# A change to a kernel

A Trainium2 kernel in raw Bass. Each change is traced through the code before it is run; then its result is given, and at the end why.

## The inputs

From the reference program:

~~~python
D_MODEL = 1024
BATCH = 1
SEQ = 128
DEPTH = 2
DEC_BATCH = 1
DEC_SEQ = 512
PAST_LEN = 128
GRID_W = 64
N_MIXERS = 2
N_DA = (DEPTH + 1) // 2
N_MLA = DEPTH // 2
DA_HEADS = 8
DA_HEAD_DIM = 64
DA_V_DIM = 2 * DA_HEAD_DIM
MLA_HEADS = 16
MLA_Q_LORA = 512
MLA_KV_LORA = 256
MLA_NOPE = 64
MLA_ROPE = 32
MLA_QK_DIM = MLA_NOPE + MLA_ROPE
MLA_V_DIM = 64
PEER_HEADS = 8
PEER_N_KEYS = 128
PEER_N_EXPERTS = PEER_N_KEYS * PEER_N_KEYS
PEER_KEY_DIM = 256
PEER_HALF = PEER_KEY_DIM // 2
PEER_TOPK = 16
Q_BLOCK = 128
TOK_BLOCK = 128
ROPE_BASE = 10000.0
EPS = 1e-6
kernel_name = "hybrid_diffattn_mla_peer_prefix_dit_step"
~~~

The reference program's inputs, by name, type and shape:

~~~text
x_prompt: float32 [1, 128, 1024]
x_sample: float32 [1, 512, 1024]
cache_da_k: float32 [1, 1, 128, 16, 64]
cache_da_v: float32 [1, 1, 128, 8, 128]
cache_mla_ckv: float32 [1, 1, 128, 256]
cache_mla_kpe: float32 [1, 1, 128, 32]
c: float32 [1, 1024]
c_ctx: float32 [1024]
norm1: float32 [2, 1024]
norm2: float32 [2, 1024]
ada_w: float32 [2, 1024, 6144]
ada_b: float32 [2, 6144]
da_wq: float32 [1, 1024, 1024]
da_wk: float32 [1, 1024, 1024]
da_wv: float32 [1, 1024, 1024]
da_wo: float32 [1, 1024, 1024]
da_q_norm: float32 [1, 64]
da_k_norm: float32 [1, 64]
da_lq1: float32 [1, 64]
da_lk1: float32 [1, 64]
da_lq2: float32 [1, 64]
da_lk2: float32 [1, 64]
da_subln: float32 [1, 128]
mla_wdq: float32 [1, 1024, 512]
mla_qa_norm: float32 [1, 512]
mla_wuq: float32 [1, 512, 1536]
mla_wdkv: float32 [1, 1024, 288]
mla_kv_norm: float32 [1, 256]
mla_wukv: float32 [1, 256, 2048]
mla_q_norm: float32 [1, 96]
mla_k_norm: float32 [1, 96]
mla_wo: float32 [1, 1024, 1024]
peer_wq: float32 [2, 1024, 2048]
peer_keys: float32 [2, 8, 2, 128, 128]
peer_u: float32 [2, 16384, 1024]
peer_v: float32 [2, 16384, 1024]
~~~

## The kernel

This version passes the check below. Parts that the changes do not touch are left out, as marked.

~~~python
from contextlib import ExitStack
import numpy as np
import concourse.bass as bass
from concourse import mybir
F32 = mybir.dt.float32
F32R = mybir.dt.float32r
U32 = mybir.dt.uint32
F16 = mybir.dt.float16
ALU = mybir.AluOpType
ACT = mybir.ActivationFunctionType
AX = mybir.AxisListType.X
P = 128
D = 1024
DC = D // P
TS, TP, TC = 512, 128, 128
T = TS + TP
TK = T + TC
SEG = ((0, 0, TS), (1, TS, T))
EPS = 1e-6
HDA, DDA, VDA = 8, 64, 128
HM, DN, DR, DV = 16, 64, 32, 64
DQ = DN + DR
GH = HM // 2
# ... lines 24 to 26 left out
NE = 2
NG = 2 * NE
GROUPS = NK // NG
TB = T // P
BT = 24
# ... lines 32 to 36 left out
N_FIRST, N_MID, N_LATE = 4, 16, 24
# ... lines 38 to 42 left out
def mixed(nc, cst, inp, outs, g_dram, x_dram):
    es = ExitStack()
    sems = {}
    def sem(name):
        if name not in sems:
            sems[name] = es.enter_context(nc.semaphore(name))
        return sems[name]
    def sb(stack, name, shape, dt=F32):
        return stack.enter_context(nc.sbuf_tensor(name, shape, dt))
    xT = sb(es, "xT", [P, DC, T])
    hT = sb(es, "hT", [P, DC, T])
    mod = sb(es, "mod", [P, 2, 48, 2])
    ada_b = sb(es, "ada_b", [P, 2, 48])
    c_in = sb(es, "c_in", [P, DC, 2])
    c_silu = sb(es, "c_silu", [P, DC, 2])
    norms = sb(es, "norms", [P, 4, DC])
    gains = sb(es, "gains", [P, 16])
    lam = sb(es, "lam", [P, 8])
    consts = sb(es, "consts", [P, 4, P])
    ind = sb(es, "ind", [P, 3, 8, 16])
    iota = sb(es, "iota", [P, P])
    rsq = sb(es, "rsq", [P, 3, TB, 16])
    eps = sb(es, "eps", [P, 1])
    small = sb(es, "small", [P, 64])
    ring = sb(es, "ring", [P, SLOTS, 4096])
    ps = es.enter_context(nc.psum_tensor("ps", [P, 8, 512], F32))
    ones, ident, rot_da, rot_pe = (consts[:, k, :] for k in range(4))
    def bank2(b, n=T, p=P):
        return ps[0:p, b:b + 2, :].rearrange("p a n -> p (a n)")[:, 0:n]
    def product(e, out, lhsT, rhs, start, stop):
        n = rhs.shape[-1]
        e.matmul(out[:, 0:512], lhsT, rhs[:, 0:512], start=start, stop=stop)
        return e.matmul(out[:, 512:n], lhsT, rhs[:, 512:n], start=start, stop=stop)
    def chunk_in(e, j):
        e.wait_ge(sem(f"chunk_in{j % SLOTS}"), 16 * (j // SLOTS + 1))
    def load_chunk(sp, ring, j, read):
        if j - SLOTS in read:
            sp.wait_ge(*read[j - SLOTS])
        sp.dma_start(ring[:, j % SLOTS, :], inp["wts"][j]).then_inc(sem(f"chunk_in{j % SLOTS}"), 16)
    def mod_rows(pe, out, w):
        for dc in range(DC):
            mm = pe.matmul(out, c_silu[:, dc, :], w[:, dc, :], start=dc == 0, stop=dc == DC - 1)
        return mm
    def mod_turn(pe, out, rows):
        for nb in range(rows.shape[-1] // P):
            mm = pe.transpose(out[:, 2 * nb:2 * nb + 2], rows[:, nb * P:(nb + 1) * P], ident[0:2, 0:2])
# ... lines 89 to 92 left out
    def scale_norm(v, l, half):
        m = mod[:, l, 24 * half + 8:24 * half + 16, :]
        return v.scalar_tensor_tensor(m, m, 1.0, norms[:, 2 * half + l, :].unsqueeze(2).to_broadcast([P, DC, 2]),
                                      ALU.add, ALU.mult)
    def modulation(ring, lam_in, indT, mrow):
        with nc.Block() as block:
# ... lines 99 to 127 left out
            def _(act):
# ... lines 129 to 131 left out
                act.activation(lam[:, 0:2], lam[:, 0:2], ACT.Exp).then_inc(sem("silu"), 1)
                for j in range(N_FIRST):
# ... lines 134 to 136 left out
                    act.copy(mrow[:, j % 2, :], ps[0:2, 4 + j % 2, :]).then_inc(sem("ada_row"), 1)
            @block.vector
            def _(v):
# ... lines 140 to 145 left out
                v.tensor_reduce(lam[:, 0:1], lam_in[:, 0, :], AX, ALU.add).then_inc(s, 1)
                v.tensor_reduce(lam[:, 1:2], lam_in[:, 2, :], AX, ALU.add).then_inc(s, 1)
# ... lines 148 to 157 left out
    def norm(l, half, sq):
        n = f"norm{half}_"
        on_act = (0, 1, 2, 3, 4, 6)
        with nc.Block() as block:
            @block.scalar
            def _(act):
                for k in on_act:
                    act.activation(sq[:, k, :], xT[:, k, :], ACT.Square).then_inc(sem(n + "sq"), 1)
                act.wait_ge(sem(n + "mm"), 1)
                act.activation(small[:, 0:TB], ps[:, 0:TB, 0], ACT.Sqrt, bias=eps[:], scale=1.0 / D).then_inc(sem(n + "sd"), 1)
            @block.tensor
            def _(pe):
                for j in range(4):
                    pe.wait_ge(sem(n + "pair"), j + 1)
# ... lines 172 to 174 left out
                mm.then_inc(sem(n + "mm"), 1)
# ... lines 176 to 181 left out
            def _(v):
# ... lines 183 to 186 left out
                for j in range(4):
                    v.wait_ge(sem(n + "sq"), (2, 4, 5, 6)[j])
                    v.tensor_tensor(sq[:, 2 * j, :], sq[:, 2 * j, :], sq[:, 2 * j + 1, :], ALU.add).then_inc(sem(n + "pair"), 1)
                v.wait_ge(sem(n + "sd"), 1)
                v.reciprocal(small[:, 8:8 + TB], small[:, 0:TB]).then_inc(r, 1)
    def normed(v, l, half):
        for k in range(DC):
            for c, a, b in SEG:
                v.scalar_tensor_tensor(hT[:, k, a:b], xT[:, k, a:b], mod[:, l, 24 * half + 8 + k, c:c + 1],
                                       bank2(6)[:, a:b], ALU.mult, ALU.mult).then_inc(sem(f"norm{half}_v"), 1)
    def shifted(act, l, half):
        for k in range(DC):
            for c, a, b in SEG:
                act.wait_ge(sem(f"norm{half}_v"), 4 + 2 * k + c)
                act.activation(hT[:, k, a:b], hT[:, k, a:b], ACT.Identity, bias=mod[:, l, 24 * half + k, c:c + 1])\
                   .then_inc(sem(f"norm{half}_h"), 1)
    def diff_qkv(ring, indT, qT, kT, V, rsq, cos, sin, scr, abuf):
# ... lines 204 to 206 left out
        with nc.Block() as block:
            @block.sync
            def _(sp):
                sp.dma_start(cos[:], inp["cos_da"]).then_inc(sem("da_in"), 16)
                sp.dma_start(sin[:], inp["sin_da"]).then_inc(sem("da_in"), 16)
                sp.dma_start(V[:, 5, :], inp["cache_v"]).then_inc(sem("da_in"), 16)
                sp.dma_start(kT[:, :, T:TK], inp["cache_k"]).then_inc(sem("da_in"), 16)
# ... lines 214 to 220 left out
                sp.dma_start(outs["da_v"], V[:, 4, :]).then_inc(sem("stored"), 16)
                sp.wait_ge(sem("k_v"), 8)
                sp.dma_start(outs["da_k"], kT[:, :, TS:T]).then_inc(sem("stored"), 16)
            @block.tensor
            def _(pe):
                def column_sums(m):
                    pe.wait_ge(sem("ad_acc"), 2 * DC * (m + 1))
                    for nb in range(2):
                        for c in range(2):
                            at = 256 + 4 * (m // 2) + 2 * nb + c
# ... lines 231 to 239 left out
                def values(i):
                    c, tb = divmod(i, 5)
                    if tb == 0:
                        chunk_in(pe, J_WV + c)
                    if i >= 4:
                        pe.wait_ge(sem("v_copied"), i - 3)
                    w = ring[:, (J_WV + c) % SLOTS, :].rearrange("p (c n) -> p c n", c=DC)
                    for dc in range(DC):
                        mm = pe.matmul(ps[:, V_BANKS[i % 4], :], hT[:, dc, tb * P:(tb + 1) * P], w[:, dc, :],
                                       start=dc == 0, stop=dc == DC - 1)
                    mm.then_inc(sem("v_mm"), 1)
# ... lines 251 to 287 left out
            def _(act):
                def swap(i):
# ... lines 290 to 292 left out
                    for b in range(4):
                        half, other = slice(32 * b, 32 * b + 32), slice(32 * (b ^ 1), 32 * (b ^ 1) + 32)
                        last = act.copy(turned[half, :], (qT, kT)[i // 8][other, i % 8, 0:T])
                        last.then_inc(sem("swapped"), 1)
# ... lines 297 to 314 left out
                act.activation(sd_k, bank2(4, T, 16), ACT.Sqrt, bias=eps[0:16], scale=1.0 / DDA).then_inc(sem("sd_a"), 1)
                for i in range(10):
                    c, tb = divmod(i, 5)
                    act.wait_ge(sem("v_mm"), i + 1)
                    act.copy(V[:, tb, c * 512:(c + 1) * 512], ps[:, V_BANKS[i % 4], :]).then_inc(sem("v_copied"), 1)
# ... lines 320 to 326 left out
            def _(v):
# ... lines 328 to 341 left out
                def rotated(i):
                    r, t = sem("rot_v"), (qT, kT)[i // 8][:, i % 8, 0:T]
# ... lines 344 to 362 left out
                v.reciprocal(rsq[:, 0], ps[:, 5, 256:256 + 16 * TB].rearrange("p (b h) -> p b h", h=16)).then_inc(sem("rs_v"), 1)
                v.wait_ge(sem("rs_v"), 2)
                v.tensor_scalar(rsq[:, 1], rsq[:, 0], -DDA ** -0.5, None, ALU.mult).then_inc(sem("rs_v"), 1)
                v.tensor_scalar(rsq[:, 2], rsq[:, 0], DDA ** -0.5, None, ALU.mult).then_inc(sem("rs_v"), 1)
# ... lines 367 to 380 left out
    def diff_attention(qT, kT, V, rsq, oT, pr, pT, zall):
        items = [(hd, qb) for hd in range(HDA) for qb in range(TB)]
        def width(qb):
            return T if qb < 4 else TP
        with nc.Block() as block:
# ... lines 386 to 389 left out
            def _(pe):
                def scores(w):
                    hd, qb = items[w]
                    for c in range(2):
                        q = qT[64 * c:64 * c + 64, hd, qb * P:(qb + 1) * P]
                        k = kT[64 * c:64 * c + 64, hd, :]
                        if w:
                            pe.wait_ge(sem("da_exp"), 2 * (w - 1) + c + 1)
                        if qb < 4:
                            pe.matmul(ps[:, 2 * c, :], q, k[:, 0:TS], start=True, stop=True)
                            mm = pe.matmul(ps[:, 2 * c + 1, 0:TC], q, k[:, T:TK], start=True, stop=True)
                        else:
                            mm = pe.matmul(ps[:, 2 * c, 0:TP], q, k[:, TS:T], start=True, stop=True)
                        mm.then_inc(sem("da_s"), 1)
                def turns(w):
                    hd, qb = items[w]
                    blocks = (0, 1, 2, 3, 5) if qb < 4 else (4,)
                    pe.wait_ge(sem("da_w"), 7 * (w + 1) + (4 if w + 1 < len(items) else 0))
                    if w >= 1:
                        pe.wait_ge(sem("da_pT"), w)
                    for k in range(len(blocks)):
                        mm = pe.transpose(bank2(4)[:, k * P:(k + 1) * P], pr[:, w % 3, 0, k * P:(k + 1) * P], ident)
                    mm.then_inc(sem("da_t"), 1)
                def values(w):
                    hd, qb = items[w]
                    blocks = (0, 1, 2, 3, 5) if qb < 4 else (4,)
                    pe.wait_ge(sem("da_pT"), w + 1)
                    if w >= 2:
                        pe.wait_ge(sem("da_o"), w - 1)
                    for k, kb in enumerate(blocks):
                        mm = pe.matmul(ps[:, 6 + w % 2, 0:P], V[:, kb, hd * P:(hd + 1) * P], pT[:, w % 2, k * P:(k + 1) * P],
                                       start=k == 0, stop=k == len(blocks) - 1)
                    mm.then_inc(sem("da_pv"), 1)
# ... lines 423 to 430 left out
            def _(v):
                s = sem("da_w")
                M = len(items)
                def z_(w):
                    return small[:, 16 * (w % 2):16 * (w % 2) + 16]
                def at(w, k):
# ... lines 437 to 439 left out
                def maxima(w):
                    hd, qb = items[w]
                    n, z = width(qb), z_(w)
                    for c in range(2):
                        v.wait_ge(sem("da_s"), 2 * w + c + 1)
                        v.tensor_reduce(z[:, c:c + 1], bank2(2 * c, n), AX, ALU.max).then_inc(s, 1)
                        v.wait_ge(s, at(w, 2 * c + 1))
                        v.tensor_scalar(z[:, 2 + c:3 + c], z[:, c:c + 1], rsq[:, 1, qb, 2 * hd + c:2 * hd + c + 1],
                                        None, ALU.mult).then_inc(s, 1)
                def weights(w):
                    hd, qb = items[w]
                    n, z = width(qb), z_(w)
                    v.wait_ge(sem("da_exp"), 2 * w + 2)
                    v.reciprocal(z[:, 7:8], z[:, 5:6]).then_inc(s, 1)
                    v.wait_ge(s, at(w, 5))
                    v.scalar_tensor_tensor(z[:, 8:9], z[:, 7:8], lam[:, 4:5], zall[:, qb, hd:hd + 1], ALU.mult, ALU.mult).then_inc(s, 1)
                    p0, p1 = pr[:, w % 3, 0, 0:n], pr[:, w % 3, 1, 0:n]
                    v.wait_ge(s, at(w, 6))
                    v.scalar_tensor_tensor(p0, p1, z[:, 8:9], p0, ALU.mult, ALU.add).then_inc(s, 1)
# ... lines 459 to 464 left out
            def _(act):
                def exps(w):
                    hd, qb = items[w]
                    n = width(qb)
                    z = small[:, 16 * (w % 2):16 * (w % 2) + 16]
                    if w >= 3:
                        act.wait_ge(sem("da_t"), w - 2)
                    for c in range(2):
                        act.wait_ge(sem("da_w"), 2 * c + 2 if w == 0 else 7 * w - 1 + 2 * c)
                        act.activation(pr[:, w % 3, c, 0:n], bank2(2 * c, n), ACT.Exp, bias=z[:, 2 + c:3 + c],
                                       scale=rsq[:, 2, qb, 2 * hd + c:2 * hd + c + 1],
                                       accum_out=z[:, 5:6] if c else zall[:, qb, hd:hd + 1]).then_inc(sem("da_exp"), 1)
                def copies(w):
                    hd, qb = items[w]
                    n = width(qb)
                    act.wait_ge(sem("da_t"), w + 1)
                    if w >= 2:
                        act.wait_ge(sem("da_pv"), w - 1)
                    act.copy(pT[:, w % 2, 0:n], bank2(4, n)).then_inc(sem("da_pT"), 1)
                def results(w):
                    hd, qb = items[w]
                    act.wait_ge(sem("da_pv"), w + 1)
                    act.copy(oT[:, hd, qb * P:(qb + 1) * P], ps[:, 6 + w % 2, 0:P]).then_inc(sem("da_o"), 1)
# ... lines 488 to 494 left out
    def diff_out(ring, oT, zall, j0, nxt, sq, rinv, hi, lo, wh, wl):
# ... lines 496 to 498 left out
        with nc.Block() as block:
# ... lines 500 to 505 left out
            def _(pe):
                def spread(h):
                    if h >= 2:
                        pe.wait_ge(sem("sub_v"), h - 1)
                    for tb in range(TB):
                        at = tb * HDA + h
                        mm = pe.matmul(bank2(4 + 2 * (h % 2))[:, tb * P:(tb + 1) * P], rinv[:, at:at + 1].to_broadcast([P, P]),
                                       ident, start=True, stop=True)
                    mm.then_inc(sem("sub_bc"), 1)
                for h in range(HDA):
                    pe.wait_ge(sem("sub_sq"), h + 1)
                    for tb in range(TB):
                        at = tb * HDA + h
# ... lines 519 to 537 left out
                    mm.then_inc(sem(n + "mm"), 1)
            @block.scalar
            def _(act):
                def round_w(nb):
# ... lines 542 to 545 left out
                        act.wait_ge(sem(n + "mm"), nb - 1)
                    w = ring[:, j % SLOTS, :].rearrange("p (c n) -> p c n", c=DC)
                    act.copy(wh[:, nb % 2], w[:, :, (nb % 4) * P:(nb % 4 + 1) * P]).then_inc(sem(n + "wh"), 1)
                for h in range(HDA):
                    if h >= 2:
                        act.wait_ge(sem("sub_mm"), h - 1)
                    act.activation(sq[:, h % 2, :], oT[:, h, :], ACT.Square).then_inc(sem("sub_sq"), 1)
# ... lines 553 to 556 left out
                for h in range(HDA):
                    act.wait_ge(sem("sub_v"), h + 1)
                    act.copy(hi[:, h, :], oT[:, h, :]).then_inc(sem(n + "oh"), 1)
# ... lines 560 to 562 left out
            def _(v):
# ... lines 564 to 569 left out
                def scaled(h):
                    v.wait_ge(sem("sub_bc"), h + 1)
                    v.scalar_tensor_tensor(oT[:, h, :], oT[:, h, :], gains[:, 2:3], bank2(4 + 2 * (h % 2)),
                                           ALU.mult, ALU.mult).then_inc(sem("sub_v"), 1)
                def rest_o(h):
                    v.wait_ge(sem(n + "oh"), h + 1)
                    v.tensor_tensor(lo[:, h, :], oT[:, h, :], hi[:, h, :].bitcast(F32), ALU.subtract).then_inc(sem(n + "ol"), 1)
# ... lines 577 to 591 left out
                    v.wait_ge(sem(n + "mm"), nb + 1)
# ... lines 593 to 598 left out
    def out_product(l, ring, oT, j0, nxt, hi, lo, wh, wl):
        n = "wo_"
        parts = ((0, 0, 320), (0, 320, TS), (1, TS, T))
        with nc.Block() as block:
# ... lines 603 to 621 left out
                    mm.then_inc(sem(n + "mm"), 1)
            @block.scalar
            def _(act):
                def round_w(nb):
# ... lines 626 to 629 left out
                        act.wait_ge(sem(n + "mm"), nb - 1)
                    w = ring[:, j % SLOTS, :].rearrange("p (c n) -> p c n", c=DC)
                    act.copy(wh[:, nb % 2], w[:, :, (nb % 4) * P:(nb % 4 + 1) * P]).then_inc(sem(n + "wh"), 1)
                round_w(0)
                for c in range(DC):
                    act.copy(hi[:, c, :], oT[:, c, :]).then_inc(sem(n + "oh"), 1)
# ... lines 636 to 638 left out
            def _(v):
# ... lines 640 to 646 left out
                for c in range(DC):
                    v.wait_ge(sem(n + "oh"), c + 1)
                    v.tensor_tensor(lo[:, c, :], oT[:, c, :], hi[:, c, :].bitcast(F32), ALU.subtract).then_inc(sem(n + "ol"), 1)
                rest_w(1)
                for nb in range(DC):
                    v.wait_ge(sem(n + "mm"), nb + 1)
# ... lines 653 to 658 left out
    def mla_compress(ring, cqT, ckvT, kpeT, kpe_sq, kpe_rot, cq_ms, cos, sin, scr, abuf, acc):
# ... lines 660 to 662 left out
        with nc.Block() as block:
            @block.sync
            def _(sp):
                sp.dma_start(cos[:], inp["cos_mla"]).then_inc(sem("mla_in"), 16)
                sp.dma_start(sin[:], inp["sin_mla"]).then_inc(sem("mla_in"), 16)
                sp.dma_start(ckvT[:, :, T:TK], inp["cache_ckv"]).then_inc(sem("mla_in"), 16)
                sp.dma_start(kpeT[:, T:TK], inp["cache_kpe"]).then_inc(sem("mla_in"), 16)
# ... lines 670 to 674 left out
                sp.dma_start(outs["ckv"], ckvT[:, :, TS:T]).then_inc(sem("stored"), 16)
                sp.wait_ge(sem("cmp_a"), 5)
                sp.dma_start(outs["kpe"], kpeT[:, TS:T]).then_inc(sem("stored"), 16)
# ... lines 678 to 680 left out
            def _(pe):
# ... lines 682 to 686 left out
                def column_sums(m):
                    pe.wait_ge(sem("ad_acc"), 2 * DC * (m + 1))
                    for nb in range(2):
                        for c in range(2):
                            at = 256 + 4 * ((m - N_MID) // 2) + 2 * nb + c
# ... lines 692 to 694 left out
                for i, (which, nb) in enumerate(parts):
# ... lines 696 to 710 left out
                    if i == 4:
                        pe.wait_ge(sem("kpe_a"), 1)
                        pe.wait_ge(sem("cmp_sd"), 1)
                        product(pe, bank2(6, TK, DR), rot_pe[0:DR, 0:DR], kpe_rot[:], True, True).then_inc(sem("kpe_mm"), 1)
# ... lines 715 to 721 left out
            def _(act):
                shifted(act, 1, 0)
                for i, (which, nb) in enumerate(parts):
                    act.wait_ge(sem("cmp_mm"), i + 1)
                    src = bank2(2 * (i % 2))
                    if i == 2:
                        act.copy(kpeT[:, 0:T], bank2(0, T, DR)).then_inc(sem("cmp_a"), 1)
# ... lines 729 to 733 left out
                        act.activation(scr[:, 3, :], bank2(6), ACT.Sqrt, bias=eps[:], scale=1.0 / KL).then_inc(sem("cmp_sd"), 1)
                        continue
                    dst = cqT[:, nb, :] if which == "q" else ckvT[:, nb, 0:T]
                    g = 3 + nb if which == "q" else 7 + nb
                    act.activation(dst, src, ACT.Identity, scale=gains[:, g:g + 1]).then_inc(sem("cmp_a"), 1)
# ... lines 739 to 752 left out
            def _(v):
# ... lines 754 to 779 left out
                v.tensor_tensor(turned, bank2(6, TK, DR), sin[0:DR, :], ALU.mult).then_inc(s, 1)
# ... lines 781 to 795 left out
    def mla_heads(g, ring, indT, cqT, ckvT, kpe_sq, kpe_rot, cq_ms, qT, kT, V, rsq, cos, sin, scr, xk, qp, turns):
# ... lines 797 to 801 left out
        items = [("rope", 0), ("rope", 1)] + [("k", b) for b in range(4)] + [("q", b) for b in range(4)]
        evicted = [2, 4, 7, 10, 13, 16, 19, 22, 25, 28]
        steps = [0, 1, 2, "turn0", 3, "turn1", 4, 5, 6, 7, 8, 9]
        slot = {step: 2 * (k % 2) for k, step in enumerate(steps)}
        cols = lambda kind: TK if kind == "k" else T
        with nc.Block() as block:
# ... lines 808 to 810 left out
                    load_chunk(sp, ring, J_GROUP + 3, {J_GROUP: (sem(n + "mm"), 10)})
                else:
                    load_chunk(sp, ring, J_WO1, {})
                    load_chunk(sp, ring, J_WO1 + 1, {J_GROUP + 2: (sem(n + "mm"), 10)})
            @block.tensor
            def _(pe):
# ... lines 817 to 829 left out
                def spread(h):
# ... lines 831 to 835 left out
                    product(pe, bank2(6, TK, DQ), indT[:, 1, h, 0:DQ], scr[0:16, 0, :], True, True).then_inc(sem(n + "bc"), 1)
                def values(i):
                    if i < 4:
                        pe.wait_ge(sem(n + "a"), 25 if i < 2 else 28)
                    else:
                        pe.wait_ge(sem(n + "vc"), i - 3)
                    for c in range(2):
                        mm = pe.matmul(ps[:, i % 4, :], ckvT[:, c, i * P:(i + 1) * P], wv[:, c], start=c == 0, stop=c == 1)
                    mm.then_inc(sem(n + "vm"), 1)
# ... lines 845 to 847 left out
                for k, i in enumerate(steps):
                    at = slot[i]
                    if k >= 2:
                        free(k)
                    if not isinstance(i, int):
                        b = int(i[-1])
                        pe.wait_ge(sem(n + "a"), evicted[b])
                        product(pe, bank2(at), rot_pe, qp[:, b, :], True, True).then_inc(sem(n + "rot"), 1)
# ... lines 856 to 866 left out
                    mm.then_inc(sem(n + "mm"), 1)
# ... lines 868 to 877 left out
                values(2)
                pe.wait_ge(sem(n + "sd"), 2)
                for tb in range(TB):
                    mm = pe.transpose(ps[:, 4, tb * 16:(tb + 1) * 16], scr[0:16, 1, tb * P:(tb + 1) * P], ident[0:16, 0:16])
                mm.then_inc(sem(n + "sdT"), 1)
                spread(7)
                for i in range(3, 6):
                    values(i)
            @block.scalar
            def _(act):
                act.copy(kT[DN:DQ, :, :], kpe_rot[:].unsqueeze(1).to_broadcast([DR, GH, TK])).then_inc(sem(n + "kpe"), 1)
                for i, (kind, b) in enumerate(items):
                    m, at = cols(kind), slot[i]
                    act.wait_ge(sem(n + "mm"), i + 1)
                    if kind == "rope":
                        act.activation(qp[:, b, :], bank2(at), ACT.Identity, scale=gains[:, 12:13]).then_inc(sem(n + "a"), 1)
                    else:
                        t, col = (qT, 9) if kind == "q" else (kT, 10)
                        for c in range(2):
                            act.activation(t[0:DN, 2 * b + c, 0:m], bank2(at, m)[DN * c:DN * (c + 1)], ACT.Identity,
# ... lines 898 to 900 left out
                    act.activation(xk[:, i % 2, 0:m], bank2(at, m), ACT.Square).then_inc(sem(n + "a"), 1)
                    if i == 6:
                        act.wait_ge(sem(n + "sq"), 6)
                        act.activation(scr[0:16, 0, :], bank2(6, TK, 16), ACT.Sqrt, bias=eps[0:16], scale=1.0 / DQ)\
                           .then_inc(sem(n + "sd"), 1)
                act.wait_ge(sem(n + "sq"), 11)
                act.activation(scr[0:16, 1, 0:T], bank2(4, T, 16), ACT.Sqrt, scale=1.0 / DQ).then_inc(sem(n + "sd"), 1)
                for i in range(6):
                    act.wait_ge(sem(n + "vm"), i + 1)
                    act.copy(V[:, i, :], ps[:, i % 4, :]).then_inc(sem(n + "vc"), 1)
            @block.vector
            def _(v):
                w = sem(n + "w")
                for b in range(2):
                    turned, at = turns[:, b, :], slot[f"turn{b}"]
                    v.wait_ge(sem(n + "rot"), b + 1)
                    v.tensor_tensor(turned, bank2(at), sin[:, 0:T], ALU.mult).then_inc(sem(n + "turned"), 1)
                    v.tensor_tensor(qp[:, b, :], qp[:, b, :], cos[:, 0:T], ALU.mult).then_inc(w, 1)
                    v.wait_ge(w, 5 * b + 1)
                    v.wait_ge(sem(n + "turned"), b + 1)
                    for j in range(4):
                        v.tensor_tensor(qT[DN:DQ, 4 * b + j, :], qp[DR * j:DR * (j + 1), b, :],
                                        turned[DR * j:DR * (j + 1)], ALU.add).then_inc(w, 1)
                v.wait_ge(sem(n + "sd"), 1)
                v.reciprocal(scr[0:16, 0, :], scr[0:16, 0, :]).then_inc(sem(n + "rs"), 1)
                for h in range(GH):
                    v.wait_ge(sem(n + "bc"), h + 1)
                    v.tensor_tensor(kT[0:DQ, h, :], kT[0:DQ, h, :], bank2(6, TK, DQ), ALU.mult).then_inc(sem(n + "k"), 1)
                v.wait_ge(sem(n + "sdT"), 1)
                v.reciprocal(rsq[:, 0], ps[:, 4, 0:16 * TB].rearrange("p (b h) -> p b h", h=16)).then_inc(w, 1)
                v.wait_ge(w, 11)
# ... lines 932 to 942 stand in the diff
                if g == 0:
                    for name in sorted(sems):
                        if name.startswith("mh_"):
# ... lines 946 to 1043 stand in the diff
        va, vb = vals[:, 0:HC:2, :], vals[:, 1:HC:2, :]
        AT_IDX, AT_RANKS, AT_SUB = 5 * HC, 5 * HC + 6, 5 * HC + 6 + 5 * HP + 6
        MATS = (4, 9, 14, 19)
        nibbles = steps[:, 2, 0:1]
        one1 = w3[:].rearrange("p (b t n) -> p b t n", b=2, t=16)
        iota_ps = ps[:, 7, 0:P]
        one2 = pqT[:].rearrange("p b i n -> p b i n")
        stage = ring[:, 1:3, 0:GROUPS * BT * NG].rearrange("p b (g t k) -> p b g t k", g=GROUPS, t=BT)
        SUB, DIRECT, SCALED = 12, 2, 6
        STEPS = TD // SUB
        early = (range(0, N_CHOICE), range(N_CHOICE, N_LATE - N_COMPRESS))[l]
        halves = xT[:].rearrange("p k n -> p (k n)")[:, 0:4096].rearrange("p (s c n) -> p s c n", s=2, c=DC)
        with nc.Block() as block:
            @block.sync
            def _(sp):
                chunk_in(sp, J_PQ[l])
# ... lines 1060 to 1072 left out
                for r in range(STEPS // 2):
                    sp.wait_ge(sem("gm_g"), 2 * (r + 1))
                    dst = g_dram[:, :, r * BT:(r + 1) * BT, :].rearrange("g p t k -> p g (t k)")
                    sp.dma_start(dst, stage[:, r % 2].rearrange("p g t k -> p g (t k)")).then_inc(sem(f"gm_out{r % 2}"), 16)
# ... lines 1077 to 1080 left out
            def _(pe):
                def project(tb, c):
# ... lines 1083 to 1088 left out
                    for q in range(4):
                        for dc in range(DC):
                            if n == 0 and q == 0:
                                pe.wait_ge(sem("norm1_h"), 2 * (dc + 1))
                            mm = pe.matmul(ps[:, 5 + n % 3, q * P:(q + 1) * P], w[:, dc, q * P:(q + 1) * P],
                                           hT[:, dc, tb * P:(tb + 1) * P], start=dc == 0, stop=dc == DC - 1)
                        if q == 1 and n:
                            scores((n - 1) // 4, (n - 1) % 4)
                    mm.then_inc(sem(n_ + "qm"), 1)
                def scores(tb, c):
                    n = 4 * tb + c
                    if n == 0:
                        pe.wait_ge(sem("keys_in"), 32 * (l + 1))
                    pe.wait_ge(sem(n_ + "qa"), n + 1)
                    if tb:
                        pe.wait_ge(sem(n_ + "sc"), n - 3)
                    for i in range(4 * c, 4 * c + 4):
                        mm = pe.matmul(ps[:, c, (i % 4) * P:(i % 4 + 1) * P], pqT[:, tb % 2, i, :],
                                       keysT[:, i, :], start=True, stop=True)
                    mm.then_inc(sem(n_ + "s"), 1)
# ... lines 1109 to 1117 left out
                def late_turn(h):
                    at = h - early[0]
                    pe.wait_ge(sem("late_row"), h + 1)
                    mod_turn(pe, ps[:, 4, 384 + 4 * at:388 + 4 * at], mrow[:, h % 2, :]).then_inc(sem("late_t"), 1)
# ... lines 1122 to 1146 left out
                pe.wait_ge(sem(n_ + "sc"), 4 * TB)
# ... lines 1148 to 1151 left out
            def _(act):
# ... lines 1153 to 1164 left out
                def tables(tb):
                    act.wait_ge(sem(n_ + "v"), tb * AT_SUB + AT_RANKS)
                    for k, src in enumerate((ranks[:], idxp[:, 1:HC:2, 1:17])):
                        act.copy(tabs[:, k], src.unsqueeze(3).to_broadcast([P, HP, 16, 16])).then_inc(sem(n_ + "tab"), 1)
                def late_row(h):
# ... lines 1170 to 1172 left out
                    act.copy(mrow[:, h % 2, :], ps[0:2, 4, 0:256]).then_inc(sem("late_row"), 1)
                def exps(tb):
                    act.wait_ge(sem(n_ + "v"), (tb + 1) * AT_SUB)
                    act.activation(fs[:, tb], fs[:, tb], ACT.Exp).then_inc(sem(n_ + "exp"), 1)
# ... lines 1177 to 1180 left out
                def scaled(r):
                    act.wait_ge(sem("gm_eq"), r + 1)
                    for t in range(DIRECT, DIRECT + SCALED):
                        at = act.activation(one2[:, r % 2, t, :], one2[:, r % 2, t, :], ACT.Identity,
                                            scale=selT[:, 2, r * SUB + t:r * SUB + t + 1])
                    at.then_inc(sem("gm_scaled"), 1)
                def evict_g(r):
# ... lines 1188 to 1193 left out
                    dst = stage[:, q, :, (r % 2) * SUB:(r % 2 + 1) * SUB, :].rearrange("p g t k -> p t g k")
                    act.copy(dst, src).then_inc(sem("gm_g"), 1)
# ... lines 1196 to 1213 left out
                act.copy(iota_ps, iota[:]).then_inc(sem("gm_iota"), 1)
# ... lines 1215 to 1224 left out
            def _(pool):
                for r in range(STEPS):
# ... lines 1227 to 1230 left out
                    for t in range(DIRECT + SCALED, SUB):
                        last = pool.tensor_scalar(one2[:, r % 2, t, :], iota[:], selT[:, 1, t0 + t:t0 + t + 1],
                                                  selT[:, 2, t0 + t:t0 + t + 1], ALU.is_equal, ALU.mult)
                    last.then_inc(sem("gm_pool"), 1)
            @block.vector
            def _(v):
# ... lines 1237 to 1240 left out
                def finish(tb):
                    f = sem(n_ + "f")
                    v.wait_ge(sem(n_ + "exp"), tb + 1)
                    v.tensor_reduce(small[:, HP:2 * HP], fs[:, tb], AX, ALU.add).then_inc(f, 1)
                    v.wait_ge(f, 3 * tb + 1)
                    v.reciprocal(small[:, 2 * HP:3 * HP], small[:, HP:2 * HP]).then_inc(f, 1)
# ... lines 1247 to 1269 left out
                def choose(tb):
                    q, k = tb % 2, tb * AT_SUB
                    for c in range(4):
# ... lines 1273 to 1279 left out
                        for i in lists:
                            v.match_replace(s2[:, i, :], vals[:, i, 0:8], sc[:, q, i, :], NEG).then_inc(s, 1)
# ... lines 1282 to 1285 left out
                        for i in lists:
                            v.max(vals[:, i, 8:16], s2[:, i, :]).then_inc(s, 1)
                        k += 8
                        done(k)
                        for i in lists:
                            v.max_index(idxu[:, i, 8:16], vals[:, i, 8:16], s2[:, i, :]).then_inc(s, 1)
# ... lines 1292 to 1324 left out
                    v.tensor_copy(small[:, 0:HP], fs[:, tb, :, 0]).then_inc(s, 1)
# ... lines 1326 to 1374 left out
    def experts(l, rows, gates, hs, ht, Us, Vs, Gt, rawu, rawv, Ws, gbuf, act4):
        n_ = "ex_"
        N = P // NE
# ... lines 1378 to 1388 left out
        with nc.Block() as block:
            @block.sync
            def _(sp):
# ... lines 1392 to 1408 left out
                sp.wait_ge(sem(n_ + "wg"), NE * (N - 1))
# ... lines 1410 to 1425 left out
            def _(pe):
# ... lines 1427 to 1472 left out
                pe.wait_ge(sem(n_ + "gelu"), NE * N)
# ... lines 1474 to 1484 left out
            def _(act):
                def round_u(i, k):
# ... lines 1487 to 1490 left out
                    act.copy(Us[0][:, k, :], rawu[:, i % 2, k * D:(k + 1) * D]).then_inc(sem(n_ + "uh"), 1)
                def round_v(i, k):
# ... lines 1493 to 1496 left out
                    act.copy(Vs[0][:, k, :], rawv[:, i % 2, k * D:(k + 1) * D]).then_inc(sem(n_ + "vh"), 1)
# ... lines 1498 to 1502 left out
                def round_w(i, k):
# ... lines 1504 to 1506 left out
                    act.copy(Ws[i % 2][0][:, k, :], Wf[:, k, :]).then_inc(sem(n_ + "wh"), 1)
# ... lines 1508 to 1511 left out
                def gates_in(i):
# ... lines 1513 to 1516 left out
                    act.copy(Gc[i % 2], Gt[:, g % 2, :, k:k + NE].rearrange("p t k -> p k t")).then_inc(sem(n_ + "gc"), 1)
                round_u(0, 0)
                for dc in range(DC):
                    act.copy(hs[0][:, dc, :], hT[:, dc, 0:TD]).then_inc(sem(n_ + "hh"), 1)
                round_u(0, 1)
                for b in range(2):
                    act.wait_ge(sem(n_ + "ht"), b + 1)
                    act.copy(ht[:, b, :], ps[:, 2 * b:2 * b + 2, :].rearrange("p a n -> p (a n)")).then_inc(sem(n_ + "htc"), 1)
# ... lines 1525 to 1542 left out
                for tb in range(3):
                    act.wait_ge(sem(n_ + "y"), NE * N + tb)
                    act.copy(Yd[tb], ps[:, 2 * tb:2 * tb + 2, :].rearrange("p a n -> p (a n)")).then_inc(sem(n_ + "yc"), 1)
# ... lines 1546 to 1620 left out
    def expert_layer(l):
        with ExitStack() as st:
# ... lines 1623 to 1635 left out
            def pair(name, shape):
                return [sb(st, f"{name}{l}{part}", shape, F32R) for part in "hl"]
            experts(l, rows, gates, pair("h", [P, DC, TD]), sb(st, f"ht{l}", [P, 2, D]), pair("U", [P, NE, D]),
                    pair("V", [P, NE, D]), ring[:, 2, 0:2 * TD * NG].rearrange("p (s t k) -> p s t k", s=2, t=TD),
                    ring[:, 0, :].rearrange("p (s n) -> p s n", s=2), ring[:, 1, :].rearrange("p (s n) -> p s n", s=2),
                    [pair("W0", [P, NE, TD]), pair("W1", [P, NE, TD])], sb(st, f"gbuf{l}", [P, GSLOTS - 2, 2 * D]),
                    sb(st, f"act4{l}", [P, 2, 4]))
    with es:
        with ExitStack() as st:
            indT = sb(st, "indT_da", [16, 2, 8, P])
            zall = sb(st, "zall", [P, TB, HDA])
            with ExitStack() as s2:
                modulation(ring, sb(s2, "lam_in", [P, 4, DDA]), indT, sb(s2, "mrow", [2, 2, 512]))
            with ExitStack() as sa:
                kT = sb(sa, "kT", [P, HDA, TK])
                norm(0, 0, kT[:, :, 0:T])
                qT = sb(sa, "qT", [P, HDA, T])
                V = sb(sa, "V", [P, 6, HDA * VDA])
                with ExitStack() as s2:
                    cos, sin = sb(s2, "cos_da", [P, T]), sb(s2, "sin_da", [P, T])
                    diff_qkv(ring, indT, qT, kT, V, rsq, cos, sin, sb(s2, "scr_da", [P, 6, T]), sb(s2, "abuf", [P, 2, 2048]))
                with ExitStack() as s2:
                    diff_attention(qT, kT, V, rsq, hT, sb(s2, "pr_da", [P, 3, 2, T]), sb(s2, "pT_da", [P, 2, T]), zall)
            with ExitStack() as s2:
                diff_out(ring, hT, zall, J_WO0, range(J_PQ[0], J_PQ[0] + 3), sb(s2, "sq_o", [P, 2, T]), sb(s2, "rinv", [P, TB * HDA]),
                         sb(s2, "oh0", [P, DC, T], F32R), sb(s2, "ol0", [P, DC, T], F32R),
                         sb(s2, "woh0", [P, 2, DC, P], F32R), sb(s2, "wol0", [P, 2, DC, P], F32R))
        expert_layer(0)
        with ExitStack() as st:
# ... lines 1665 to 1673 left out
                        load_chunk(sp, ring, j, {})
            with ExitStack() as s2:
                norm(1, 0, sb(s2, "sq_mla", [P, DC, T]))
            with ExitStack() as sa:
                cqT = sb(sa, "cqT", [P, 4, T])
                ckvT = sb(sa, "ckvT", [P, 2, TK])
                kpeT, kpe_sq, kpe_rot = (sb(sa, name, [DR, TK]) for name in ("kpeT", "kpe_sq", "kpe_rot"))
                cq_ms = sb(sa, "cq_ms", [P, T])
                cos, sin = sb(sa, "cos_mla", [P, TK]), sb(sa, "sin_mla", [P, TK])
                with ExitStack() as s2:
                    mla_compress(ring, cqT, ckvT, kpeT, kpe_sq, kpe_rot, cq_ms, cos, sin, sb(s2, "scr_c", [P, 6, T]),
                                 sb(s2, "abuf_c", [P, 2, 2048]), sb(s2, "acc_c", [P, 2, 2, 256]))
                qT, kT = sb(sa, "qTm", [P, GH, T]), sb(sa, "kTm", [P, GH, TK])
                V = sb(sa, "Vm", [P, 6, GH * DV])
                for g in range(2):
                    with ExitStack() as s2:
# ... lines 1690 to 1696 stand in the diff
                            sb(s2, "wol1", [P, 2, DC, P], F32R))
        expert_layer(1)
        with nc.Block() as block:
            @block.sync
            def _(sp):
                sp.wait_ge(sem("stored"), 128)
LAM_INIT = 0.8 - 0.6 * float(np.exp(-0.3 * 0))
OUTS = {"y": (P, DC, T), "da_k": (P, HDA, TP), "da_v": (TP, HDA * VDA), "ckv": (P, 2, TP), "kpe": (DR, TP)}
def rope_tables():
    f = np.float32
    row = np.repeat(np.arange(TS // 64, dtype=f), 64)
    col = np.tile(np.arange(64, dtype=f), TS // 64)
    out = []
    for rows, width, first, d in ((64, T, 0, 64), (DR, TK, 0, DR)):
        cos, sin = np.ones((rows, width), f), np.zeros((rows, width), f)
        h = d // 2
        inv = (f(1.0) / (f(10000.0) ** (np.arange(0, h, 2, dtype=f) / f(h)))).astype(f)
        for j in range(d):
            pos = row if j < h else col
            ang = (pos * inv[(j % h) % (h // 2)]).astype(f)
            cos[first + j, :TS], sin[first + j, :TS] = np.cos(ang), np.sin(ang)
# ... lines 1718 to 1730 left out
def chunked(w, cols=512):
    K, N = w.shape
    a = np.asarray(w).reshape(K // P, P, N // cols, cols).transpose(2, 1, 0, 3).reshape(N // cols, P, (K // P) * cols)
    return np.pad(a, ((0, 0), (0, 0), (0, 4096 - a.shape[2])))
PAIRED = np.array([64 * c + 32 * half + 16 * pair + j for c in range(2) for pair in range(2) for half in range(2)
                   for j in range(16)])
def kernel(**inputs):
# ... lines 1738 to 1748 left out
    for g in range(2):
        q = a["mla_wuq"][0][:, g * GH * DQ:(g + 1) * GH * DQ].reshape(QL, GH, DQ)
# ... lines 1751 to 1781 left out
    both = np.zeros((P, P), f)
# ... lines 1783 to 1819 left out
    g_dram = nc.dram_tensor("gates", (GROUPS, P, TD, NG), F32, kind="Internal").ap()
# ... lines 1821 to 1829 left out
~~~

## The check

Each version is built for the chip and then run in the instruction-level simulator with its race detector on. The run must end, and the outputs must be finite and agree with the reference within bounds. A version can fail by a data race, a semaphore race, a deadlock, NaN or inf, wrong values, a read of memory that it has not written, or a refusal by the build. The simulator fills memory that was never written with NaN and refuses most reads of bytes that still belong to an earlier tile.

## Change 1, to the kernel above

~~~diff
--- before.py
+++ after.py
@@ -932,11 +932,18 @@
                 v.tensor_scalar(rsq[:, 1], rsq[:, 0], -DQ ** -0.5, None, ALU.mult).then_inc(w, 1)
                 v.tensor_scalar(rsq[:, 2], rsq[:, 0], DQ ** -0.5, None, ALU.mult).then_inc(w, 1)
     def mla_attention(g, qT, kT, V, rsq, oT, pr, pT):
-        items = [(h, qb) for h in range(GH) for qb in range(TB)]
+        items = [(2 * pair + c, qb) for pair in range(GH // 2) for qb in range(TB) for c in range(2)]
         n_ = "ma_"
-        o = g * len(items)
-        def width(qb):
-            return T if qb < 4 else TP
+        N = len(items)
+        o, ou = g * N, g * N // 2
+        def width(i):
+            return T if items[i][1] < 4 else TP
+        def scaled(i):
+            return 4 * o + (2 * i + 2 if i < 2 else 4 * i - 2)
+        def weighed(i):
+            return 4 * o + (4 * i + 8 if i < N - 2 else 2 * N + 2 * i + 2)
+        def scores_at(i):
+            return bank2(2 * (i % 2), width(i))
         with nc.Block() as block:
             @block.sync
             def _(sp):
@@ -946,98 +953,92 @@
                             sp.sem_clear(sems[name])
             @block.tensor
             def _(pe):
-                def scores(w):
-                    h, qb = items[w]
-                    q, k, b = qT[0:DQ, h, qb * P:(qb + 1) * P], kT[0:DQ, h, :], 2 * (w % 2)
-                    if w >= 2:
-                        pe.wait_ge(sem(n_ + "exp"), o + w - 1)
+                def scores(i):
+                    h, qb = items[i]
+                    q, k, b = qT[0:DQ, h, qb * P:(qb + 1) * P], kT[0:DQ, h, :], 2 * (i % 2)
+                    if i >= 2:
+                        pe.wait_ge(sem(n_ + "exp"), o + i - 1)
                     if qb < 4:
                         pe.matmul(ps[:, b, :], q, k[:, 0:TS], start=True, stop=True)
                         mm = pe.matmul(ps[:, b + 1, 0:TC], q, k[:, T:TK], start=True, stop=True)
                     else:
                         mm = pe.matmul(ps[:, b, 0:TP], q, k[:, TS:T], start=True, stop=True)
                     mm.then_inc(sem(n_ + "s"), 1)
-                def turns(w):
-                    h, qb = items[w]
+                def turns(i):
+                    pe.wait_ge(sem(n_ + "w"), weighed(i))
+                    if i >= 1:
+                        pe.wait_ge(sem(n_ + "pT"), o + i)
+                    for k in range(width(i) // P):
+                        mm = pe.transpose(bank2(4)[:, k * P:(k + 1) * P], pr[:, i % 4, k * P:(k + 1) * P], ident)
+                    mm.then_inc(sem(n_ + "t"), 1)
+                def values(u):
+                    qb = items[2 * u][1]
                     blocks = (0, 1, 2, 3, 5) if qb < 4 else (4,)
-                    pe.wait_ge(sem(n_ + "w"), 4 * (o + w + 1) + (2 if w + 1 < len(items) else 0))
-                    if w >= 1:
-                        pe.wait_ge(sem(n_ + "pT"), o + w)
-                    for k in range(len(blocks)):
-                        mm = pe.transpose(bank2(4)[:, k * P:(k + 1) * P], pr[:, w % 3, 0, k * P:(k + 1) * P], ident)
-                    mm.then_inc(sem(n_ + "t"), 1)
-                def values(w):
-                    h, qb = items[w]
-                    blocks = (0, 1, 2, 3, 5) if qb < 4 else (4,)
-                    pe.wait_ge(sem(n_ + "pT"), o + w + 1)
-                    if w >= 2:
-                        pe.wait_ge(sem(n_ + "o"), o + w - 1)
+                    pe.wait_ge(sem(n_ + "pT"), o + 2 * u + 2)
+                    if u >= 2:
+                        pe.wait_ge(sem(n_ + "o"), ou + u - 1)
                     for k, kb in enumerate(blocks):
-                        mm = pe.matmul(ps[:, 6 + w % 2, 0:P], V[:, kb, (h // 2) * P:(h // 2 + 1) * P],
-                                       pT[:, w % 2, k * P:(k + 1) * P], start=k == 0, stop=k == len(blocks) - 1)
+                        for c in range(2):
+                            h = items[2 * u + c][0]
+                            mm = pe.matmul(ps[DV * c:DV * (c + 1), 6 + u % 2, 0:P], V[:, kb, h * DV:(h + 1) * DV],
+                                           pT[:, (2 * u + c) % 4, k * P:(k + 1) * P], start=k == 0, stop=k == len(blocks) - 1)
                     mm.then_inc(sem(n_ + "pv"), 1)
-                for w in range(len(items) + 3):
-                    if w < len(items):
-                        scores(w)
-                    if w >= 3:
-                        values(w - 3)
-                    if 2 <= w < len(items) + 2:
-                        turns(w - 2)
+                for i in range(N + 5):
+                    if i < N:
+                        scores(i)
+                    if i >= 5 and i % 2:
+                        values((i - 5) // 2)
+                    if 2 <= i < N + 2:
+                        turns(i - 2)
             @block.vector
             def _(v):
                 s = sem(n_ + "w")
-                def maxima(w):
-                    n = width(items[w][1])
-                    z = small[:, 16 * (w % 2):16 * (w % 2) + 16]
-                    v.wait_ge(sem(n_ + "s"), o + w + 1)
-                    v.tensor_reduce(z[:, 0:1], bank2(2 * (w % 2), n), AX, ALU.max).then_inc(s, 1)
-                    v.wait_ge(s, 4 * o + (1 if w == 0 else 4 * w - 1))
-                    h, qb = items[w]
+                def z_(i):
+                    return small[:, 16 * (i % 4):16 * (i % 4) + 16]
+                def maxima(i):
+                    (h, qb), z = items[i], z_(i)
+                    v.wait_ge(sem(n_ + "s"), o + i + 1)
+                    v.tensor_reduce(z[:, 0:1], scores_at(i), AX, ALU.max).then_inc(s, 1)
+                    v.wait_ge(s, scaled(i) - 1)
                     v.tensor_scalar(z[:, 2:3], z[:, 0:1], rsq[:, 1, qb, h:h + 1], None, ALU.mult).then_inc(s, 1)
-                def weights(w):
-                    n = width(items[w][1])
-                    z = small[:, 16 * (w % 2):16 * (w % 2) + 16]
-                    v.wait_ge(sem(n_ + "exp"), o + w + 1)
+                def weights(i):
+                    z, p0 = z_(i), pr[:, i % 4, 0:width(i)]
+                    v.wait_ge(sem(n_ + "exp"), o + i + 1)
                     v.reciprocal(z[:, 6:7], z[:, 4:5]).then_inc(s, 1)
-                    v.wait_ge(s, 4 * (o + w) + 3 + (2 if w + 1 < len(items) else 0))
-                    p0 = pr[:, w % 3, 0, 0:n]
+                    v.wait_ge(s, weighed(i) - 1)
                     v.tensor_scalar(p0, p0, z[:, 6:7], None, ALU.mult).then_inc(s, 1)
                 maxima(0)
-                for w in range(len(items)):
-                    if w + 1 < len(items):
-                        maxima(w + 1)
-                    weights(w)
+                maxima(1)
+                for i in range(N):
+                    if i + 2 < N:
+                        maxima(i + 2)
+                    weights(i)
             @block.scalar
             def _(act):
-                def exps(w):
-                    h, qb = items[w]
-                    n = width(qb)
-                    z = small[:, 16 * (w % 2):16 * (w % 2) + 16]
-                    if w >= 3:
-                        act.wait_ge(sem(n_ + "t"), o + w - 2)
-                    act.wait_ge(sem(n_ + "w"), 4 * o + (2 if w == 0 else 4 * w))
-                    act.activation(pr[:, w % 3, 0, 0:n], bank2(2 * (w % 2), n), ACT.Exp, bias=z[:, 2:3],
+                def exps(i):
+                    h, qb = items[i]
+                    z = small[:, 16 * (i % 4):16 * (i % 4) + 16]
+                    if i >= 4:
+                        act.wait_ge(sem(n_ + "t"), o + i - 3)
+                    act.wait_ge(sem(n_ + "w"), scaled(i))
+                    act.activation(pr[:, i % 4, 0:width(i)], scores_at(i), ACT.Exp, bias=z[:, 2:3],
                                    scale=rsq[:, 2, qb, h:h + 1], accum_out=z[:, 4:5]).then_inc(sem(n_ + "exp"), 1)
-                def copies(w):
-                    h, qb = items[w]
-                    n = width(qb)
-                    act.wait_ge(sem(n_ + "t"), o + w + 1)
-                    if w >= 2:
-                        act.wait_ge(sem(n_ + "pv"), o + w - 1)
-                    act.copy(pT[:, w % 2, 0:n], bank2(4, n)).then_inc(sem(n_ + "pT"), 1)
-                def results(w):
-                    h, qb = items[w]
-                    act.wait_ge(sem(n_ + "pv"), o + w + 1)
-                    r = 64 * (h % 2)
-                    act.copy(oT[r:r + 64, (g * GH + h) // 2, qb * P:(qb + 1) * P], ps[r:r + 64, 6 + w % 2, 0:P])\
-                       .then_inc(sem(n_ + "o"), 1)
-                for w in range(len(items) + 3):
-                    if w < len(items):
-                        exps(w)
-                    if 2 <= w < len(items) + 2:
-                        copies(w - 2)
-                    if w >= 3:
-                        results(w - 3)
+                def copies(i):
+                    act.wait_ge(sem(n_ + "t"), o + i + 1)
+                    if i >= 4:
+                        act.wait_ge(sem(n_ + "pv"), ou + i // 2 - 1)
+                    act.copy(pT[:, i % 4, 0:width(i)], bank2(4, width(i))).then_inc(sem(n_ + "pT"), 1)
+                def results(u):
+                    h, qb = items[2 * u]
+                    act.wait_ge(sem(n_ + "pv"), ou + u + 1)
+                    act.copy(oT[:, (g * GH + h) // 2, qb * P:(qb + 1) * P], ps[:, 6 + u % 2, 0:P]).then_inc(sem(n_ + "o"), 1)
+                for i in range(N + 5):
+                    if i < N:
+                        exps(i)
+                    if 2 <= i < N + 2:
+                        copies(i - 2)
+                    if i >= 5 and i % 2:
+                        results((i - 5) // 2)
     def expert_choice(l, w3, pqT, keysT, selT, rows, gates, steps, sc, s2, cand, c2, vals, idxu, posu, idxp, ranks, posh,
                       shift, fs, first, eq, tabs, sel, mrow):
         n_ = "ch_"
@@ -1690,7 +1691,7 @@
                         mla_heads(g, ring, indT, cqT, ckvT, kpe_sq, kpe_rot, cq_ms, qT, kT, V, rsq, cos, sin,
                                   sb(s2, f"scr_m{g}", [16, 2, TK]), sb(s2, f"xk{g}", [P, 2, TK]), hT[:, 4:6, :], hT[:, 6:8, :])
                     with ExitStack() as s2:
-                        mla_attention(g, qT, kT, V, rsq, hT, sb(s2, f"pr_m{g}", [P, 3, 1, T]), sb(s2, f"pT_m{g}", [P, 2, T]))
+                        mla_attention(g, qT, kT, V, rsq, hT, sb(s2, f"pr_m{g}", [P, 4, T]), (hT[:, 4:8, :], cqT)[g])
             with ExitStack() as s2:
                 out_product(1, ring, hT, J_WO1, range(J_PQ[1], J_PQ[1] + 3), sb(s2, "oh1", [P, DC, T], F32R),
                             sb(s2, "ol1", [P, DC, T], F32R), sb(s2, "woh1", [P, 2, DC, P], F32R),
~~~

### Trace

1. Hunks in order.
 - `items`: pairs of heads for each query block; `o, ou`; helpers `width`, `scaled`, `weighed`, `scores_at` (banks 0-1 and 2-3).
 - PE: `scores` renamed; `turns` reads `pr[:, i % 4]` into banks 4-5; `values(u)` handles two heads into bank `6 + u % 2`, partition halves 0-63 and 64-127; the loop runs to N+5.
 - Vector: `small` slots `16 * (i % 4)`, two `maxima` ahead.
 - ACT: `exps`, `copies` with four slots; `results(u)` copies 128 partitions.
 - Call: `pr_m` becomes [P,4,T]; `pT` becomes `hT[:, 4:8, :]` for g=0 and `cqT` for g=1.

2. Item order. GH=8 and TB=5 give N=40, with items (0,0),(1,0),(0,1),(1,1), and so on. Item 2u and 2u+1 share qb and are heads 2·pair and 2·pair+1. `values` takes `items[2 * u][1]` for both, which is right. `o` is 0/40, `ou` 0/20; `g * N // 2` parses as (40g)//2 = 20g.

3. Do the counts of `ma_w` match Vector's order? The order is maxima(0): 1,2; maxima(1): 3,4; maxima(2): 5,6; weights(0): 7,8; maxima(3): 9,10; weights(1): 11,12. `scaled`: 2, 4, then 4·2-2=6, 4·3-2=10. `weighed`: 8, 12. Middle, i=20: before maxima(20) come 20 maxima and 18 weights, 76, so its end is 78 = 4·20-2. Tail: weights(37) ends after 40 maxima and 38 weights, 156 = 4·37+8; i=38 gives 80+76+2=158; i=39 gives 160. The total 160 equals the base 4o for g=1. `scaled(i) - 1` is the reduce and `weighed(i) - 1` the reciprocal, so both same-engine reads after writes wait on their producer. All four count cases agree.

4. Score banks. scores(i) rewrites banks 2·(i%2) after `exp >= o + i - 1`, which is exps(i-2) complete. exps(i-2) itself waited `scaled(i-2)`, so the max over that bank was over too. Vector and ACT never read it together, since exps(i) starts only after tensor_scalar(i). Width 640 covers bank b fully and 128 columns of b+1; width 128 covers what `ps[:, b, 0:TP]` writes. No unwritten column is read.

5. The `pr` ring. exps(i) writes slot i%4 after `t >= o + i - 3`; the turn of item i-4 brings t to o+i-3. turns(i-4) had waited `weighed(i-4)`, so Vector's in-place scaling was finished. turns(i) waits `weighed(i)` and, for banks 4-5, `pT >= o + i`, which is copies(i-1). For i=0 with g=1 the previous use lies in an earlier block.

6. Are four z slots enough? Slots end at column 64, the width of `small`. maxima(i+4) runs in Vector trip i+2, after weights(i) in trip i waited for exps(i), the reader of z[2:3]. exps(i+4) overwrites z[4:5]; it waits t for turns(i), hence for `weighed(i)`, past the reciprocal that read it. z[6:7] is rewritten by weights(i+4), many same-semaphore waits after tensor_scalar(i).

7. The `pT` ring. copies(i) for i>=4 waits `pv >= ou + i // 2 - 1`. Slot i%4 last held item i-4, unit i//2-2, whose finish makes pv = ou+i//2-1. i=4: 1; i=5: 1; i=6: 2; i=39: 18, unit 17 holding items 34 and 35. Exact. values(u) waits `pT >= o + 2 * u + 2`, copies(2u+1).

8. Output bank. values(u) rewrites bank 6+u%2 after `o >= ou + u - 1`, results(u-2). results(u) waits `ou + u + 1`. The increment sits on the last matmul (c=1); does it cover the c=0 group? The Trainium skill's TensorE page states that matmuls start and complete in program order, so it does.

9. Two accumulation groups are open at once in one bank: c=0 and c=1 both `start` at k=0, interleaved. Does the second start wipe the first group's bits? The PSUM page says clearing works per bank × 32-partition quadrant written. M=64 from partition 0 touches quadrants 0-1, and from 64 quadrants 2-3; they are disjoint, and groups in different quadrants of one bank are stated to be independent. At k=1, c=0's bits are still set and it adds. The tiles are column tiles, both with K=128 rows, so the row-tile collision does not arise.

10. Operand legality: lhsT `V[:, kb, h*64:(h+1)*64]` is [128,64], up to column 512 of Vm's 512; rhs [128,128]; output [64,128] at partition 0 or 64, both legal column positions. All are F32. `results` copies ps 128 partitions to oT 128 partitions with index (8g+2·pair)//2 = 4g+pair; head 2·pair sits in rows 0-63 as before.

11. Aliasing of `pT`. At g=0, oT is `hT` and results write indices 0-3, while pT is 4-7: disjoint. `hT[:, 4:6]` and `hT[:, 6:8]` are mla_heads' `qp` and `turns`. Does mla_heads(1) need the old values? Its items again start with ("rope", 0), whose `act.activation(qp[:, b, :], ...)` writes qp, and `turned` is written by Vector before use, so no. At g=1 results write hT 4-7, and pT is `cqT`, [P,4,T], in `sa`, still allocated. Its last reader is mla_heads(1), since out_product takes hT. g=0 leaves cqT intact for heads(1). Each phase is its own Block, and no printed DMA touches cqT or hT here.

12. Space: pr grows from 7680 to 10240 bytes, and the 5120-byte pT allocation goes. Net is 2560 bytes less per partition.

13. Does any cycle of waits form? PE trip i: scores(i), values, turns(i-2); ACT trip i: exps(i), copies(i-2), results. turns(0) in PE trip 2 needs w=8, so maxima(2), whose scores(2) was issued just before. exps(4) needs turns(0), trip 2. copies(4), ACT trip 6, needs values(0), PE trip 5, which needs copies(1), ACT trip 3. values(2), PE trip 9, needs results(0), ACT trip 5. General: values(u) in trip 2u+5 needs copies(2u+1) in ACT trip 2u+3; copies(2u+4) in trip 2u+6 needs values(u). turns(i-2) in PE trip i needs copies(i-3) in ACT trip i-1, behind exps(i-1), which needs scores(i-1) and turns(i-5), both earlier. Tail: turns(39) in trip 41, values(19) in trip 43, inside range(45). No cycle.

14. Leftovers: the sync branch still clears only `mh_` names, while all changed waits use `ma_`. Whether left-out lines wait on `ma_pv` or `ma_o`, which now total 40, cannot be seen; no printed line does.

15. Weighing: every wait matches its producer exactly, including tails and g=1. The riskiest access is the pair of interleaved accumulation groups in bank 6+u%2, closed by the `DV * c` partition halves in separate quadrants; next is pT over hT/cqT, closed by the disjoint index 4g+pair and the last use of cqT. The forecast is a pass.

Verdict before the run: it passes the check (chance of passing: 90 in 100).

### Result

The version passed the check. It also gave the right result on a Trainium2 chip.

## Why change 1 passed

A near version failed with a data race:

~~~text
PsumBankConflict: PSUM bank conflict (core 0): DVE READ(ps) and the earlier PE WRITE(ps) both use PSUM bank 1, partitions 0-31, and nothing orders them: the earlier instruction is PE instruction #8471 and engine DVE is only synchronized with PE instructions through #8470.
Prior Instruction I-20704 :  PE Matmult out=[dt.float32@ps_set+640:[[4096, 128], [1, 384]]] in=[dt.float32@kTm_set+768:[[6144, 96], [1, 384]], dt.float32@qTm_set+640:[[5120, 96], [1, 128]]] start_tensor_calc=True stop_tensor_calc=True tile_size=(128, 128) tile_position=(0, 0) 
[cut]
~~~

From that version to this one (the hunks that bear on the fault; 3 others are left out):

~~~diff
--- before.py
+++ after.py
@@ -68,5 +68,4 @@
     ps = es.enter_context(nc.psum_tensor("ps", [P, 8, 512], F32))
     ones, ident, rot_da, rot_pe = (consts[:, k, :] for k in range(4))
-    flat_ps = ps[:].rearrange("p a n -> p (a n)")
     def bank2(b, n=T, p=P):
         return ps[0:p, b:b + 2, :].rearrange("p a n -> p (a n)")[:, 0:n]
@@ -933,29 +932,4 @@
                 v.tensor_scalar(rsq[:, 1], rsq[:, 0], -DQ ** -0.5, None, ALU.mult).then_inc(w, 1)
                 v.tensor_scalar(rsq[:, 2], rsq[:, 0], DQ ** -0.5, None, ALU.mult).then_inc(w, 1)
-    def score_pieces(k, slot):
-        blocks = lambda a, b: k[:, a * P:(b + 1) * P].rearrange("p (b n) -> p b n", n=P)[:, 0:b - a + 1:b - a]
-        lat, ctx = k[:, 0:TS], k[:, T:TK]
-        return (((0, 512, lat), (512, 128, ctx)),
-                ((0, 384, k[:, 0:3 * P]), (384, 256, blocks(3, 5))),
-                ((0, 256, blocks(3, 5)), (256, 384, k[:, 0:3 * P])),
-                ((0, 128, ctx), (128, 512, lat)))[slot]
-    KEY_BLOCKS = ((0, 1, 2, 3, 5), (0, 1, 2, 3, 5), (3, 5, 0, 1, 2), (5, 0, 1, 2, 3))
-    def key_blocks(qb, slot):
-        return KEY_BLOCKS[slot] if qb < 4 else (4,)
-    def score_at(slot, n):
-        return flat_ps[:, T * slot:T * slot + n]
-    def turn_at(slot, n):
-        return flat_ps[:, 4 * T + T * slot:4 * T + T * slot + n]
-    def value_at(slot):
-        return flat_ps[:, 6 * T + P * slot:6 * T + P * (slot + 1)]
-    def all_scores(pe, out, q, k, qb, slot):
-        if qb == 4:
-            return pe.matmul(out[:, 0:P], q, k[:, TS:T], start=True, stop=True)
-        for at, n, keys in score_pieces(k, slot):
-            dst = out[:, at:at + n]
-            if len(keys.shape) == 3:
-                dst = dst.rearrange("p (b n) -> p b n", n=P)
-            mm = pe.matmul(dst, q, keys, start=True, stop=True)
-        return mm
     def mla_attention(g, qT, kT, V, rsq, oT, pr, pT):
         items = [(2 * pair + c, qb) for pair in range(GH // 2) for qb in range(TB) for c in range(2)]
@@ -969,4 +943,6 @@
         def weighed(i):
             return 4 * o + (4 * i + 8 if i < N - 2 else 2 * N + 2 * i + 2)
+        def scores_at(i):
+            return bank2(2 * (i % 2), width(i))
         with nc.Block() as block:
             @block.sync
@@ -980,27 +956,31 @@
                 def scores(i):
                     h, qb = items[i]
-                    if i >= 4:
-                        pe.wait_ge(sem(n_ + "exp"), o + i - 3)
-                    all_scores(pe, score_at(i % 4, T), qT[0:DQ, h, qb * P:(qb + 1) * P], kT[0:DQ, h, :], qb, i % 4)\
-                        .then_inc(sem(n_ + "s"), 1)
+                    q, k, b = qT[0:DQ, h, qb * P:(qb + 1) * P], kT[0:DQ, h, :], 2 * (i % 2)
+                    if i >= 2:
+                        pe.wait_ge(sem(n_ + "exp"), o + i - 1)
+                    if qb < 4:
+                        pe.matmul(ps[:, b, :], q, k[:, 0:TS], start=True, stop=True)
+                        mm = pe.matmul(ps[:, b + 1, 0:TC], q, k[:, T:TK], start=True, stop=True)
+                    else:
+                        mm = pe.matmul(ps[:, b, 0:TP], q, k[:, TS:T], start=True, stop=True)
+                    mm.then_inc(sem(n_ + "s"), 1)
                 def turns(i):
                     pe.wait_ge(sem(n_ + "w"), weighed(i))
-                    if i >= 2:
-                        pe.wait_ge(sem(n_ + "pT"), o + i - 1)
+                    if i >= 1:
+                        pe.wait_ge(sem(n_ + "pT"), o + i)
                     for k in range(width(i) // P):
-                        mm = pe.transpose(turn_at(i % 2, T)[:, k * P:(k + 1) * P], pr[:, i % 4, k * P:(k + 1) * P], ident)
+                        mm = pe.transpose(bank2(4)[:, k * P:(k + 1) * P], pr[:, i % 4, k * P:(k + 1) * P], ident)
                     mm.then_inc(sem(n_ + "t"), 1)
                 def values(u):
                     qb = items[2 * u][1]
+                    blocks = (0, 1, 2, 3, 5) if qb < 4 else (4,)
                     pe.wait_ge(sem(n_ + "pT"), o + 2 * u + 2)
                     if u >= 2:
                         pe.wait_ge(sem(n_ + "o"), ou + u - 1)
-                    last = width(2 * u) // P - 1
-                    for k in range(last + 1):
-                        for i in (2 * u, 2 * u + 1):
-                            h, kb = items[i][0], key_blocks(qb, i % 4)[k]
-                            half = slice(DV * (i % 2), DV * (i % 2 + 1))
-                            mm = pe.matmul(value_at(u % 2)[half], V[:, kb, h * DV:(h + 1) * DV],
-                                           pT[:, i % 4, k * P:(k + 1) * P], start=k == 0, stop=k == last)
+                    for k, kb in enumerate(blocks):
+                        for c in range(2):
+                            h = items[2 * u + c][0]
+                            mm = pe.matmul(ps[DV * c:DV * (c + 1), 6 + u % 2, 0:P], V[:, kb, h * DV:(h + 1) * DV],
+                                           pT[:, (2 * u + c) % 4, k * P:(k + 1) * P], start=k == 0, stop=k == len(blocks) - 1)
                     mm.then_inc(sem(n_ + "pv"), 1)
                 for i in range(N + 5):
@@ -1019,5 +999,5 @@
                     (h, qb), z = items[i], z_(i)
                     v.wait_ge(sem(n_ + "s"), o + i + 1)
-                    v.tensor_reduce(z[:, 0:1], score_at(i % 4, width(i)), AX, ALU.max).then_inc(s, 1)
+                    v.tensor_reduce(z[:, 0:1], scores_at(i), AX, ALU.max).then_inc(s, 1)
                     v.wait_ge(s, scaled(i) - 1)
                     v.tensor_scalar(z[:, 2:3], z[:, 0:1], rsq[:, 1, qb, h:h + 1], None, ALU.mult).then_inc(s, 1)
~~~

The easiest place to break is a PSUM bank shared by PE and a reader. Here `scores_at(i)` is `bank2(2 * (i % 2), width(i))`, so item 0 uses banks 0-1 and item 1 uses banks 2-3. PE rewrites a pair only after `pe.wait_ge(sem(n_ + "exp"), o + i - 1)`, that is, after the exponential of item i-2. The near version packed scores with `flat_ps[:, T * slot:T * slot + n]`. Slot 0 covers columns 0-639 and slot 1 starts at column 640, while bank 1 is columns 512-1023. The message names PE #8471, writing `ps_set+640` for 384 columns. By its operand offsets 768 and 640 this is head 1, query block 0: the first piece of item 1. DVE was ordered only through #8470, so the read is likely the `tensor_reduce` of item 0, whose columns 512-639 lie in bank 1. Disjoint columns do not help: the PSUM page guards by bank × quadrant, and the message gives partitions 0-31. Turns and results are kept apart as well: turns use banks 4-5 under the `pT` wait, and `6 + u % 2` alternates output banks under the `o` wait. The two interleaved value groups write partitions 0-63 and 64-127, in different quadrants, so neither `start` clears the other's bits.

The trace in hindsight. The forecast was right. Step 4 decided it, by placing items in banks 0-1 and 2-3 and matching the rewrite to `exp >= o + i - 1`; steps 8 and 9 did the same for the output bank. The recount gives the same values: `weighed` ends at 156, 158 and 160, item 39 waits for unit 17, and space falls by 2560 bytes. The pass settles step 11's reuse of hT and cqT for `pT`, step 9's interleaved groups and step 13's wait order; the correct run on a Trainium2 chip supports steps 9 and 11 there too. Step 14 left one doubt on left-out lines, whether they wait on `ma_pv` or `ma_o`, and the pass closes it for this check.

To carry over. When a change repacks or rotates PSUM score buffers, convert each slot's column range to banks and check that no other engine can be reading a bank that PE writes, even in disjoint columns. When two accumulation groups that both `start` interleave in one bank, check that their outputs lie in different 32-partition quadrants.
